# A change to a kernel

A Trainium2 kernel in raw Bass. Each change is traced through the code before it is run; then its result is given, and at the end why.

## The inputs

From the reference program:

~~~python
D_MODEL = 2048
BATCH = 1
SEQ = 256
DEPTH = 2
D_MIX = D_MODEL
GLA_HEADS = 4
GLA_DK = D_MIX // 16
GLA_DV = D_MIX // 8
GLA_GATE_RANK = 16
GLA_GATE_TAU = 16.0
GLA_CHUNK = 64
DSA_HEADS = 8
DSA_HEAD_DIM = 128
IDX_HEADS = 16
IDX_DIM = 64
DSA_TOPK_MAX = 256
DSA_Q_BLOCK = 64
ROPE_THETA = 500000.0
ROPE_FRACTION = 4
D_FF = 4 * D_MODEL
EPS = 1e-6
NEG_INF = -1e30
IN_SPLITS = (
    GLA_HEADS * GLA_DK,
    GLA_HEADS * GLA_DK,
    GLA_HEADS * GLA_DV,
    GLA_HEADS * GLA_DV,
    GLA_GATE_RANK,
    DSA_HEADS * DSA_HEAD_DIM,
    DSA_HEADS * DSA_HEAD_DIM,
    DSA_HEADS * DSA_HEAD_DIM,
    IDX_HEADS * IDX_DIM,
    IDX_DIM,
    IDX_HEADS,
)
D_IN = sum(IN_SPLITS)
kernel_name = "hybrid_gla_dsa_sandwich_trunk"
_drawn_inputs = setup_inputs
def setup_inputs(seed: int = 0) -> dict:
    key = jax.random.key(seed)
    ks = jax.random.split(key, 16)
    f32 = jnp.float32
    def gain(k, shape):
        return 1.0 + 0.02 * jax.random.normal(k, shape, f32)
    def dense(k, shape, fan_in):
        return jax.random.normal(k, shape, f32) * (fan_in ** -0.5)
    x = jax.random.normal(ks[0], (BATCH, SEQ, D_MODEL), f32)
    positions = jnp.broadcast_to(jnp.arange(SEQ, dtype=jnp.int32)[None, :], (BATCH, SEQ))
    return {
        "x": x,
        "positions": positions,
        "norm_mix_pre": gain(ks[1], (DEPTH, D_MODEL)),
        "w_in": dense(ks[2], (DEPTH, D_MODEL, D_IN), D_MODEL),
        "gla_wa2": dense(ks[3], (DEPTH, GLA_GATE_RANK, GLA_HEADS * GLA_DK), GLA_GATE_RANK),
        "gla_ba": 0.02 * jax.random.normal(ks[4], (DEPTH, GLA_HEADS * GLA_DK), f32),
        "gla_norm": gain(ks[5], (DEPTH, GLA_DV)),
        "w_out": dense(ks[6], (DEPTH, D_MIX, D_MODEL), D_MIX),
        "norm_mix_post": gain(ks[7], (DEPTH, D_MODEL)),
        "norm_ffn_pre": gain(ks[8], (DEPTH, D_MODEL)),
        "w_up": dense(ks[9], (DEPTH, D_MODEL, D_FF), D_MODEL),
        "w_down": dense(ks[10], (DEPTH, D_FF, D_MODEL), D_FF),
        "norm_ffn_post": gain(ks[11], (DEPTH, D_MODEL)),
    }
def setup_inputs(seed=0):
    import zlib
    import numpy as np
    out = dict(_drawn_inputs(seed))
    spreads = {}
    factors = {'gla_ba': 4.254}
    for name, (base, spread) in spreads.items():
        noise = np.random.default_rng([zlib.crc32(name.encode()), seed]).standard_normal(out[name].shape)
        drawn = base * np.exp(spread * noise) if base else spread * noise
        out[name] = jnp.asarray(drawn.astype(out[name].dtype))
    for name, factor in factors.items():
        out[name] = (out[name] * factor).astype(out[name].dtype)
    return out
~~~

## The kernel

This version passes the check below. Parts that the changes do not touch are left out, as marked.

~~~python
from contextlib import ExitStack
import numpy as np
import concourse.bass as bass
from concourse import mybir
from concourse.alu_op_type import AluOpType as ALU
F32 = mybir.dt.float32
F32R = mybir.dt.float32r
I32 = mybir.dt.int32
ACT = mybir.ActivationFunctionType
AX_X = mybir.AxisListType.X
P = 128
SEQ, D, DEPTH, D_FF = 256, 2048, 2, 8192
TT = SEQ // P
KT = D // P
GH, DK, DV, RANK, TAU, CHUNK = 4, 128, 256, 16, 16.0, 64
NCH = SEQ // CHUNK
AH, DH = 8, 128
# ... lines 18 to 29 left out
BLK = 1024
RAW, HIS, QB = 8, 4, 4
MISC_W = DI + IH
O_T, O_TOK, O_OUT, O_FFN = 1, 9, 15, 19
NQ, UP, DN = 4, 4, 4
OCTETS = O_FFN + NQ * (UP + DN)
# ... lines 36 to 39 left out
A_MISC, A_T, A_TOK, A_OUT, A_FFN = -1, 0, 8, 11, 13
PAIR_USES = A_FFN + NQ * (UP + DN // 2)
FILLS = [(name, i) for name, n in (
    ("norm1", 8), ("rb", 1), ("z", 2), ("iw", 1), ("log0", 4), ("log1", 8), ("sc0", 2), ("pt0", 2),
    ("sc1", 4), ("pv0", 2), ("pt1", 4), ("kd", 2), ("at", 1), ("pv1", 2), ("ds", 6), ("o", 4), ("ot", 4),
    ("norm2", 8)) for i in range(n)]
BANKS = 4
BANK, USES = {}, [0] * BANKS
for _i, _f in enumerate(FILLS):
    BANK[_f] = (_i % BANKS, USES[_i % BANKS])
    USES[_i % BANKS] += 1
PER = dict(gr_hi=1, gr_lo=1, ssq=10, ms=2, r0=5, rstd=2, y_hi=16, half=50, rot=52, scaled=1,
# ... lines 52 to 60 stand in the diff
def rope_constants():
    c = np.zeros((P, 4), np.float32)
    for col, dim in ((0, DH), (2, DI)):
        r = dim // ROPE_FRACTION
        inv = np.float32(ROPE_THETA) ** (-(np.arange(0, r, 2, dtype=np.float32) / np.float32(r)))
        for p in range(P):
            d = p % dim
            if d < r:
                c[p, col] = inv[d % (r // 2)]
                c[p, col + 1] = -1.0 if d < r // 2 else 1.0
# ... lines 71 to 73 left out
def trunk(nc, x, positions, norm_mix_pre, w_in, gla_wa2, gla_ba, gla_norm, w_out, norm_mix_post,
          norm_ffn_pre, w_up, w_down, norm_ffn_post, rope_c, out):
    with ExitStack() as ctx:
        top = [-(-nc.sbuf_base // 64) * 64]
        def place(name, shape, dt=F32, at=None):
            where = top[0] if at is None else at
            if at is None:
                top[0] += -(-int(np.prod(shape[1:])) * 4 // 32) * 32
            return nc.alloc_sbuf_tensor_at(name, shape, dt, offset=where)
        KB = 1024
# ... lines 84 to 91 left out
        U = top[0]
        u = place("u", [P, QT, 2 * SEQ], F32R)
        oT = place("oT", [P, KT, 2 * SEQ], F32R, at=U)
        probs = place("probs", [P, AH, SEQ], at=U)
# ... lines 96 to 104 left out
        facc = place("facc", [P, TT, D])
        dv = place("dv", [P, TT, AH * DH], at=FA)
        gv = place("gv", [P, TT, GH * DV], at=FA + 8 * KB)
        TS = top[0]
        ts = place("ts", [P, 32, SEQ])
        ptT = place("ptT", [P, AH, TT, P], at=TS)
        states = place("states", [P, NCH - 1, GH, DV], at=TS + 8 * KB)
        kd = place("kd", [P, TT, GH * DK], at=TS + 20 * KB)
        gpost = place("gpost", [P, D], at=TS)
        u2 = place("u2", [P, 2, 2, SEQ], at=TS + 8 * KB)
        gains_in = place("gains_in", [P, P], at=TS)
        gg = place("gg", [P, TT, GH * DV])
        misc = place("misc", [P, SEQ])
        GR = top[0]
        gr = place("gr", [P, SEQ])
        w_gr = place("w_gr", [P, KT, RANK], at=GR)
        ikz = place("ikz", [P, 2, SEQ])
        rot = place("rot", [P, 2, 2, SEQ])
# ... lines 123 to 129 stand in the diff
        score = place("score", [P, TT, SEQ])
        scr = place("scr", [P, 2, 2, SEQ])
        ZB = top[0]
        zb = place("zb", [P, GH, SEQ])
        gr_hi = place("gr_hi", [P, KT, RANK], F32R, at=ZB)
        gr_lo = place("gr_lo", [P, KT, RANK], F32R, at=ZB + KB)
        iw = place("iw", [P, TT, IH])
        top8 = place("top8", [P, TT, 8])
        decay = place("decay", [P, GH, NCH])
# ... lines 139 to 142 left out
        rc = place("rc", [P, 4])
        assert top[0] <= nc.sbuf_usable_end, top[0] - nc.sbuf_usable_end
        scr_gate = place("scr_gate", [P, TT, 2, 512], at=U)
        pos_i = place("pos_i", [P, SEQ], I32, at=U)
# ... lines 147 to 149 left out
        acc = ctx.enter_context(nc.psum_tensor("acc", [P, 4, 512], F32))
        work = ctx.enter_context(nc.psum_tensor("work", [P, BANKS, 512], F32))
        def sem(name):
            return ctx.enter_context(nc.semaphore(name))
        landed = [sem(f"landed{i}") for i in range(RAW)]
        block_done = sem("block_done")
        hi_done, lo_done = sem("hi_done"), sem("lo_done")
        acc_free = [sem(f"acc_free{i}") for i in range(2)]
        bank_ready = [sem(f"bank_ready{i}") for i in range(BANKS)]
        bank_free = [sem(f"bank_free{i}") for i in range(BANKS)]
        S = {n: sem("s_" + n) for n in PER}
        wa2_in, gnorm_in, gpost_in, w_gr_in = (sem(n) for n in ("wa2_in", "gnorm_in", "gpost_in", "w_gr_in"))
# ... lines 162 to 169 stand in the diff
        w_out_v = w_out.rearrange("l (k p) c -> p l k c", p=P)
        w_up_v = w_up.rearrange("l (k p) c -> p l k c", p=P)
        w_dn_v = w_down.rearrange("l (k p) c -> p l k c", p=P)
        def used_misc(ring, slot):
# ... lines 174 to 176 left out
        def pair_free(L, pair, use):
            return L * (PAIR_USES + pair) + (pair + use + 1)
        block = ctx.enter_context(nc.Block())
        @block.sync
        def _(sp):
            def load(slot, number, src, k, c):
                sp.wait_ge(block_done, number + 1)
                sp.dma_start(raw[:, slot, 0:k * c].rearrange("p (k c) -> p k c", k=k),
                             src.rearrange("p l k c -> p (l k) c")).then_inc(landed[slot], 16)
            def misc_quad(L, number, half):
                w = MISC_W if half else 512
                for j in range(half * QB, half * QB + QB):
                    load(j, number + j, w_in_v[:, bass.ds(L, 1), 2 * j:2 * j + 2, D_IN - w:D_IN], 2, w)
            def feature_octet(L, number, w, col):
                for j in range(RAW):
                    half, b = j // QB, j % QB
                    load(j, number + j, w[:, bass.ds(L, 1), 4 * b:4 * b + 4, bass.ds(col + 256 * half, 256)], 4, 256)
# ... lines 194 to 202 stand in the diff
                    .then_inc(landed[j], 16)
            with sp.Fori(0, DEPTH) as L:
                n0 = L * (8 * OCTETS)
                sp.dma_start(w_gr[:], w_in_v[:, bass.ds(L, 1), :, COL["gr"]:COL["gr"] + RANK]
                             .rearrange("p l k c -> p (l k) c")).then_inc(w_gr_in, 16)
                misc_quad(L, n0, 1)
                for g, name in enumerate(T_COLS):
                    with sp.Fori(0, 2) as i:
                        feature_octet(L, n0 + i * 8 + 8 * (O_T + 2 * g), w_in_v, i * 512 + COL[name])
                for g, name in enumerate(TOK_COLS):
                    with sp.Fori(0, 2) as i:
                        token_octet(L, n0 + i * 8 + 8 * (O_TOK + 2 * g), w_in_v, straight, i * 512 + COL[name])
                with sp.Fori(0, 4) as i:
                    token_octet(L, n0 + i * 8 + 8 * O_OUT, w_out_v, OUT_ROWS, i * 512)
                with sp.Fori(0, NQ) as q:
                    nq = n0 + q * (8 * (UP + DN)) + 8 * O_FFN
                    with sp.Fori(0, UP) as i:
                        feature_octet(L, nq + i * 8, w_up_v, q * (QT * P) + i * 512)
# ... lines 221 to 239 stand in the diff
            pool.memset(eps_c[:], EPS).then_inc(consts, 1)
            pool.memset(one_c[:], 1.0).then_inc(consts, 1)
# ... lines 242 to 252 stand in the diff
                def give(name):
                    got[name] += 1
                    return S[name], 1
                def ready(f):
                    b, n = BANK[f]
                    wait(bank_ready[b], L * USES[b] + n + 1)
                def row(src):
                    return src[bass.ds(L, 1)].rearrange("l c -> (l c)").partition_broadcast(P)
# ... lines 261 to 264 left out
                pool.dma_start(wa2[0:RANK, :], gla_wa2[bass.ds(L, 1)].rearrange("l r c -> (l r) c")) \
                    .then_inc(wa2_in, 16)
                pool.dma_start(gnorm[:], row(gla_norm)).then_inc(gnorm_in, 16)
                for t in range(TT):
                    wait(S["relu_used"], at("relu_used", 4 + 8 * t))
                    hide_future(t).then_inc(*give("causal"))
                for t in range(TT):
                    wait(S["masked"], at("masked", t + 1))
                    hide_future(t).then_inc(*give("allowed"))
                b_at, n_at = BANK["at", 0]
                wait(bank_free[b_at], L * USES[b_at] + n_at + 2)
                for c in range(2):
                    v = at_sb[c * CHUNK:(c + 1) * CHUNK].rearrange("p t g c -> p (t g) c")
                    pool.affine_select(out=v, in_=v, compare_op=ALU.is_ge, fill=0.0, base=0,
                                       pattern=[[0, TT * GH], [1, CHUNK]], channel_multiplier=-1) \
                        .then_inc(*give("at_masked"))
                ready(("pv1", 1))
                pool.dma_start(gpost[:], row(norm_mix_post)).then_inc(gpost_in, 16)
                wait(S["h_done"], at("h_done", NORM + 1))
                pool.dma_start(gpost[:], row(norm_ffn_post)).then_inc(gpost_in, 16)
                wait(S["h_done"], at("h_done", 2 * NORM + 1))
            for n in ("causal", "allowed", "at_masked"):
                assert got[n] == PER[n], (n, got[n])
        @block.scalar
        def _(act):
            got = dict.fromkeys(PER, 0)
            steps = [0]
            def split_hi(number, slot0, landed_n, n=BLK, blocks=range(QB)):
                for b in blocks:
# ... lines 294 to 300 stand in the diff
            act.wait_ge(set_dve, SET_DVE_ARGS)
# ... lines 302 to 308 stand in the diff
                def at(name, n):
                    return L * PER[name] + n
                def give(name):
                    got[name] += 1
                    return S[name], 1
                def step(a):
                    steps[0] += 1
                    a.then_inc(act_step, 1)
                    act.wait_ge(act_step, L * ACT_STEPS + steps[0])
                def split(o, half, i8=0, i16=0, n=BLK):
                    split_hi(n0 + i8 + (8 * o + half * QB), half * QB, l0 + i16 + 16 * (o + 1), n)
                def split_block(o, half, b, n=BLK):
                    split_hi(n0 + (8 * o + half * QB), half * QB, l0 + 16 * (o + 1), n, [b])
                def ready(f):
                    b, n = BANK[f]
                    act.wait_ge(bank_ready[b], L * USES[b] + n + 1)
                    return work[:, b, :]
                def taken(f):
                    return bank_free[BANK[f][0]], 1
                def rsqrt(src, cols, scale=1.0, bias=0.0):
                    step(act.activation(stat[:, 2, 0:cols], src, ACT.Ln, scale=scale, bias=bias))
                    act.activation(stat[:, 3, 0:cols], stat[:, 2, 0:cols], ACT.Exp, scale=-0.5) \
                        .then_inc(*give("r0"))
                def pre_norm():
                    for t in range(TT):
                        a = act.activation(facc[:, t, :], h[:, t, :], ACT.Square, accum_out=stat[:, 0, t:t + 1])
                    a.then_inc(*give("ssq"))
# ... lines 336 to 340 left out
                def y_hi(i, which, g0):
                    bank = ready((f"norm{which}", i))
                    for c in range(2):
                        k = 2 * i + c
                        a = act.activation(y[:, k, 0:SEQ], bank[:, c * SEQ:(c + 1) * SEQ], ACT.Copy,
                                           scale=gains[:, g0 + k:g0 + k + 1])
                    a.then_inc(*give("y_hi"))
                def block_squares(c, src, block):
                    for t in range(TT):
                        a = act.activation(y_scr[:, t, c], src[:, t, :], ACT.Square, accum_out=block(t))
                    return a
                def second_half(pair, number):
                    act.wait_ge(block_done, done(number))
                    act.activation(scr[:, pair], acc[:, 2 * pair:2 * pair + 2, SEQ:2 * SEQ], ACT.Copy) \
                        .then_inc(S["half"], 1)
                def token_out(j, dst):
                    act.wait_ge(block_done, done(n0 + (8 * (O_TOK + j) + RAW - 1)))
                    pair = j % 2
                    for t in range(TT):
                        a = act.activation(dst[:, t, :], acc[:, 2 * pair + t, :], ACT.Copy, scale=pre[:, 0, t:t + 1])
# ... lines 361 to 367 stand in the diff
                    y_hi(i, 1, 0)
                for b in range(QB - 1):
                    split_block(O_T, 0, b)
                act.wait_ge(block_done, done(n0 + (RAW - 1)))
                for i, rows in enumerate((MISC_W, RANK)):
                    act.activation(scr[0:rows, 0, i, :], acc[0:rows, 2 + i, SEQ:2 * SEQ], ACT.Copy) \
                        .then_inc(*give("half"))
                split_block(O_T, 0, QB - 1)
                def features(g):
                    with act.Fori(0, 2) as i:
                        o = O_T + 2 * g
                        for half in range(2):
                            split(o + half, 1 - half, i * 8, i * 16)
                            second_half(half, n0 + i * 8 + (8 * o + half * QB + QB - 1))
                act.wait_ge(S["h_done"], at("h_done", NORM))
                pre_norm()
                act.wait_ge(acc_free[1], pair_free(L, 1, A_MISC) + 1)
# ... lines 385 to 397 left out
                act.activation(zb[:], zb[:], ACT.Ln, bias=one_c[:, 0:1]).then_inc(*give("zl"))
                for n, f in enumerate([("log0", i) for i in range(4)] + [("log1", i) for i in range(8)]):
                    bank = ready(f)
                    if n >= BANKS:
                        act.wait_ge(S["relu_used"], at("relu_used", n - BANKS + 1))
                    act.activation(relus[:, n % BANKS, :], bank, ACT.Relu).then_inc(*taken(f))
                def exps(t):
                    act.wait_ge(S["negmax"], at("negmax", t + 1))
# ... lines 406 to 408 left out
                    e.then_inc(*give("expd"))
# ... lines 410 to 418 left out
                def attended(t):
                    for i in range(2):
                        k0 = KT // 2 + 4 * i
                        act.activation(oT[:, k0:k0 + 4, t * P:(t + 1) * P],
                                       ready((f"pv{t}", i)).rearrange("p (a q) -> p a q", q=P), ACT.Copy) \
                            .then_inc(*give("pv_hi"))
                def gate_exp(j):
                    act.wait_ge(acc_free[j], pair_free(L, j, A_TOK + 2) + 1)
# ... lines 427 to 429 left out
                    act.activation(v, v, ACT.Exp, scale=-1.0).then_inc(*give("gate_e"))
# ... lines 431 to 440 left out
                act.activation(za[:], zb[:], ACT.Exp, scale=1.0 / TAU).then_inc(*give("eb"))
                act.activation(kinv[:], zb[:], ACT.Exp, scale=-1.0 / TAU).then_inc(*give("enb"))
# ... lines 443 to 448 left out
                act.activation(za[:], za[:], ACT.Exp, scale=-1.0 / TAU).then_inc(*give("edec"))
# ... lines 450 to 457 left out
                split(O_TOK + 4, 1)
                split(O_TOK + 5, 0)
# ... lines 460 to 462 left out
                split(O_TOK + 5, 1)
                split(O_OUT, 0)
                token_out(5, gg[:, :, 512:1024])
                gate_exp(1)
                for t in range(TT):
                    for gp in range(2):
                        bank = ready(("o", 2 * t + gp))
                        for c in range(2):
                            g = t * GH + 2 * gp + c
                            a = act.activation(y_scr[:, 0, g * DV:(g + 1) * DV], bank[:, c * DV:(c + 1) * DV], ACT.Square,
                                               accum_out=stat[:, 0, g:g + 1])
# ... lines 474 to 492 stand in the diff
                    with act.Fori(0, UP) as i:
                        i8 = (i + q * (UP + DN)) * 8
                        for half in range(2):
                            split(O_FFN + half, 1 - half, i8, i8 * 2)
                            second_half(half, n0 + i8 + (8 * O_FFN + half * QB + QB - 1))
                            act.wait_ge(S["squared"], i * 2 + q * 8 + at("squared", 1 + half))
                            act.activation(u[:, bass.ds(i * 4 + 2 * half, 2), 0:SEQ], u2[:, half], ACT.Copy) \
                                .then_inc(S["u_hi"], 1)
                    if first:
                        act.wait_ge(S["h_done"], at("h_done", 2 * NORM))
                        pre_norm()
                    if not last:
                        with act.Fori(0, DN // 2) as i:
                            for j in range(2):
                                down(q, i, j)
                def down(q, i, j):
                    i8 = (i * 2 + q * (UP + DN)) * 8
                    split(O_FFN + UP + j, 1, i8, i8 * 2)
                    split(O_FFN + UP + j + 1, 0, i8, i8 * 2)
# ... lines 512 to 515 left out
                for j in range(DN):
                    down(NQ - 1, j // 2, j % 2)
                    act.wait_ge(acc_free[j % 2], pair_free(L, j % 2, PAIR_USES - DN // 2 + j // 2) + 1)
                    c = slice(512 * j, 512 * (j + 1))
                    block_squares(c, facc[:, :, c], lambda t: stat[:, 0, 4 * t + j:4 * t + j + 1]) \
                        .then_inc(*give("ssq"))
                post_norm(2)
                act.wait_ge(S["h_done"], at("h_done", 2 * NORM + 1))
            assert steps[0] == ACT_STEPS, steps
            for n in ("gr_hi", "y_hi", "r0", "zl", "eb", "enb", "edec", "expd", "pv_hi", "ossq",
                      "ot_hi", "gate_e"):
                assert got[n] == PER[n], (n, got[n])
        @block.tensor
        def _(pe):
            pe.wait_ge(consts, CONSTS)
# ... lines 531 to 538 stand in the diff
                    return L * PER[name] + n
                def need(name, n=None):
                    pe.wait_ge(S[name], at(name, PER[name] if n is None else n))
                def fill(f):
                    b, n = BANK[f]
                    pe.wait_ge(bank_free[b], L * USES[b] + n + 1)
                    return work[:, b, :]
# ... lines 546 to 550 left out
                def norm_transposes(which, chunks):
                    for i in chunks:
                        bank = fill((f"norm{which}", i))
                        pe.wait_ge(S["h_done"], at("h_done", (which - 1) * NORM + i + 1))
# ... lines 555 to 567 left out
                def feature_octet(number, uses, before=None):
                    for half in range(2):
                        pe.wait_ge(acc_free[half], uses + pair_free(L, half, 0))
# ... lines 571 to 582 left out
                def token_octet(number, pair, uses, xs, order, before=None):
                    pe.wait_ge(acc_free[pair], uses + pair_free(L, pair, 0))
# ... lines 585 to 600 left out
                for j in range(RAW):
                    norm_transposes(1, range(BANKS) if j == 0 else [j + BANKS - 1] if j + BANKS - 1 < NORM else [])
                    if j == 0:
                        need("gr_lo")
                        pe.wait_ge(acc_free[1], pair_free(L, 1, A_MISC))
                    taken(("norm1", j))
                    pe.wait_ge(lo_done, n0 + (j + 1))
# ... lines 608 to 692 left out
                for j in range(2):
                    pe.wait_ge(acc_free[j], pair_free(L, j, A_TOK + 1))
# ... lines 695 to 707 left out
                for n in range(NCH):
                    t, c = n // 2, n % 2
                    for g in range(GH):
                        col = (t * GH + g) * CHUNK
# ... lines 712 to 719 left out
                for j in range(2):
                    pe.wait_ge(acc_free[j], pair_free(L, j, A_TOK + 2))
                for t in range(TT):
                    taken(("kd", t))
                for n in range(NCH - 1):
                    t, rows = n // 2, slice((n % 2) * CHUNK, (n % 2 + 1) * CHUNK)
                    for gp in range(2):
# ... lines 727 to 731 left out
                        mm.then_inc(*filled(("ds", 2 * n + gp)))
# ... lines 733 to 737 left out
                for t in range(TT):
                    for gp in range(2):
                        bank = fill(("o", 2 * t + gp))
                        pe.sem_inc(pe_stood, 1)
# ... lines 742 to 794 left out
        def _(dve):
            got = dict.fromkeys(PER, 0)
# ... lines 797 to 803 left out
            def split_lo(number, slot0, n=BLK, blocks=range(QB)):
                for b in blocks:
                    dve.wait_ge(hi_done, number + (b + 1))
                    dve.tensor_tensor(lo[:, slot0 + b, 0:n], raw[:, slot0 + b, 0:n],
                                      hi[:, b, 0:n].bitcast(F32), ALU.subtract).then_inc(lo_done, 1)
            n_set = [0]
            def set_up(i):
# ... lines 811 to 819 stand in the diff
            set_up(dve.tensor_scalar(turns[:], angle[:], 1 / two_pi, magic, ALU.mult, ALU.add))
            set_up(dve.tensor_scalar(turns[:], turns[:], magic, None, ALU.subtract))
            for part in (c1, c2, c3):
                set_up(dve.scalar_tensor_tensor(angle[:], turns[:], -part, angle[:], ALU.mult, ALU.add))
            set_up(dve.tensor_scalar(angle[:], angle[:], below_pi, -below_pi, ALU.min, ALU.max))
# ... lines 825 to 836 stand in the diff
            with dve.Fori(0, DEPTH) as L:
                n0 = L * (8 * OCTETS)
                def at(name, n):
                    return L * PER[name] + n
                def need(name, n=None):
                    dve.wait_ge(S[name], at(name, PER[name] if n is None else n))
                def give(name):
                    got[name] += 1
                    return S[name], 1
                def step(i):
                    steps[0] += 1
                    i.then_inc(dve_step, 1)
# ... lines 849 to 856 stand in the diff
                    b, n = BANK[f]
                    dve.wait_ge(bank_ready[b], L * USES[b] + n + 1)
                    return work[:, b, :]
                def in_sbuf(f):
# ... lines 861 to 864 left out
                def newton(cols):
                    ms, r0, a, r = (stat[:, i, 0:cols] for i in (1, 3, 4, 5))
                    got["r0"] += 1
                    dve.wait_ge(S["r0"], at("r0", got["r0"]))
                    step(dve.scalar_tensor_tensor(a, ms, -0.5, r0, ALU.mult, ALU.mult))
                    step(dve.tensor_tensor(a, a, r0, ALU.mult))
                    step(dve.scalar_tensor_tensor(r, a, 1.5, r0, ALU.add, ALU.mult))
                def rstd_of(size, cols):
                    step(dve.tensor_scalar(stat[:, 1, 0:cols], stat[:, 0, 0:cols], 1.0 / size, EPS, ALU.mult, ALU.add))
                    newton(cols)
                def pre_norm(n):
# ... lines 876 to 880 left out
                    dve.tensor_scalar(pre[:, 2, :], r, float(DH ** -0.5), None, ALU.mult).then_inc(*give("rstd"))
                    dve.wait_ge(S["rstd"], at("rstd", got["rstd"]))
                    held()
                def update(i, which):
# ... lines 885 to 888 left out
                    v.then_inc(*give("h_done"))
# ... lines 890 to 898 left out
                def mean_squares():
                    step(dve.tensor_reduce(stat[:, 4, 0:TT], stat[:, 0, :].rearrange("p (t b) -> p t b", t=TT),
                                           AX_X, ALU.add))
                    dve.tensor_scalar(stat[:, 1, 0:TT], stat[:, 4, 0:TT], 1.0 / D, EPS, ALU.mult, ALU.add) \
                        .then_inc(*give("ms"))
                def weigh(dst, src):
                    return dve.tensor_tensor(dst, src[0], src[1].unsqueeze(1).to_broadcast([P, TT, 512]), ALU.mult)
                def rope(v, table, mask, count, dst):
# ... lines 907 to 914 left out
                    dve.tensor_tensor(v, v, cos, ALU.mult).then_inc(S["rot"], 1)
                    dve.wait_ge(S["rot"], count(3))
                    for d in dst[:-1]:
# ... lines 918 to 927 stand in the diff
                    if i >= NORM - QB:
                        split_block(0, 1, i - (NORM - QB), 2 * MISC_W)
                    y_lo(i, 1, 0)
                for b in range(QB - 1):
                    split_block(O_T, 0, b)
                for i, (rows, dst) in enumerate(((MISC_W, misc), (RANK, gr))):
                    dve.wait_ge(S["half"], at("half", i + 1))
                    v = dve.tensor_tensor(dst[0:rows, :], acc[0:rows, 2 + i, 0:SEQ], scr[0:rows, 0, i, :], ALU.add)
                v.then_inc(acc_free[1], 1)
                split_block(O_T, 0, QB - 1)
                def features(g):
                    with dve.Fori(0, 2) as i:
                        for half in range(2):
                            split(O_T + 2 * g + half, 1 - half, i * 8)
                            dve.wait_ge(S["half"], i * 2 + at("half", 3 + 4 * g + half))
                            v, dst = fresh[:, half], ts[:, bass.ds(i * 4 + (8 * g + 2 * half), 2), :]
                            dve.tensor_tensor(v, acc[:, 2 * half:2 * half + 2, 0:SEQ], scr[:, half], ALU.add) \
                                .then_inc(acc_free[half], 1)
                            dve.wait_ge(acc_free[half], i + pair_free(L, half, A_T + 2 * g + 1))
# ... lines 947 to 962 left out
                dve.tensor_tensor(gr[0:RANK, :], gr[0:RANK, :], rb[0:RANK, :], ALU.mult).then_inc(*give("scaled"))
# ... lines 964 to 975 left out
                dve.scalar_tensor_tensor(zb[:], za[:], -1.0, za[:], ALU.mult, ALU.max).then_inc(*give("zabs"))
                features(3)
                def sum_heads(t, i, n):
# ... lines 979 to 992 left out
                    v.then_inc(*give("relu_used"))
                    dve.wait_ge(S["relu_used"], at("relu_used", n + 1))
# ... lines 995 to 1005 left out
                def bias():
                    for t in range(TT):
                        s = score[:, t, 0:(t + 1) * P]
                        dve.tensor_scalar(s, s, 10 * NEG, NEG, ALU.is_gt, ALU.mult).then_inc(*give("masked"))
# ... lines 1010 to 1012 left out
                def softmax_in(t):
# ... lines 1014 to 1024 left out
                    dve.tensor_scalar(smax[:, 0, :], smax[:, 0, :], -1.0, None, ALU.mult).then_inc(*give("negmax"))
                def softmax_out(t):
# ... lines 1027 to 1030 left out
                    dve.tensor_tensor(v, v, smax[:, 2, :].unsqueeze(2).to_broadcast([P, AH, keys]), ALU.mult) \
                        .then_inc(*give("probs"))
# ... lines 1033 to 1062 left out
                v.then_inc(*give("zsc"))
# ... lines 1064 to 1069 left out
                dve.scalar_tensor_tensor(v, v, float(DK ** -0.5), za[:], ALU.mult, ALU.mult).then_inc(*give("gla_q"))
# ... lines 1071 to 1074 left out
                dve.tensor_tensor(zc, bc, bc[:, :, CHUNK - 1:CHUNK].to_broadcast([P, GH * NCH, CHUNK]), ALU.subtract) \
                    .then_inc(*give("edin"))
                need("enb")
                k = ts[:, T_GK:T_GK + GH, :]
                dve.tensor_tensor(kinv[:], kinv[:], k, ALU.mult).then_inc(*give("gla_kinv"))
# ... lines 1080 to 1084 left out
                dve.tensor_tensor(k, k, za[:], ALU.mult).then_inc(*give("gla_k"))
# ... lines 1086 to 1090 left out
                for n in range(NCH - 1):
                    for gp in range(2):
# ... lines 1093 to 1096 left out
                        else:
                            in_sbuf(("ds", 2 * (n - 1) + gp))
# ... lines 1099 to 1105 left out
                split(O_TOK + 5, 1)
                split(O_OUT, 0)
                gate(1)
                need("ossq")
                rstd_of(DV, TT * GH)
                for t in range(TT):
                    for gp in range(2):
                        f = ("o", 2 * t + gp)
                        for c in range(2):
                            g = 2 * gp + c
                            v = gg[:, t, g * DV:(g + 1) * DV]
# ... lines 1117 to 1145 stand in the diff
                        y_lo(i - 3, 2, KT)
                def quarter(q, first=False, last=False):
                    with dve.Fori(0, UP) as i:
                        i8 = (i + q * (UP + DN)) * 8
                        for half in range(2):
                            split(O_FFN + half, 1 - half, i8)
                            g = i * 2 + q * 8
                            dve.wait_ge(S["half"], g + at("half", 3 + 16 + half))
                            dve.tensor_tensor(u2[:, half], acc[:, 2 * half:2 * half + 2, 0:SEQ], scr[:, half], ALU.add) \
                                .then_inc(acc_free[half], 1)
                            dve.wait_ge(acc_free[half], i + q * (UP + DN // 2) + pair_free(L, half, A_FFN + 1))
# ... lines 1157 to 1159 left out
                            ut = bass.ds(i * 4 + 2 * half, 2)
# ... lines 1161 to 1164 left out
                    if not last:
                        with dve.Fori(0, DN // 2) as i:
                            for j in range(2):
                                down(q, i, j, first)
                def down(q, i, j, first=False):
# ... lines 1170 to 1176 stand in the diff
                        v = facc[:, t, bass.ds(i * 1024 + j * 512, 512)]
                        if first:
                            v = dve.tensor_scalar(v, a, r2, None, ALU.mult)
# ... lines 1180 to 1185 stand in the diff
                quarter(NQ - 1, last=True)
                dve.wait_ge(gpost_in, L * 32 + 32)
                for j in range(DN):
                    down(NQ - 1, j // 2, j % 2)
                    need("ssq", S_DOWN + j)
# ... lines 1191 to 1205 stand in the diff
def kernel(**inputs):
    import concourse.bacc as bacc
    from concourse.bass_utils import run_bass_kernel_spmd
    nc = bacc.Bacc("TRN2", target_bir_lowering=False, num_devices=1)
# ... lines 1210 to 1213 left out
    args.append(nc.dram_tensor("out", (1, SEQ, D), F32, kind="ExternalOutput").ap())
    trunk(nc, *args)
    return run_bass_kernel_spmd(nc, [arrays], core_ids=[0]).results[0]["out"]
~~~

## The check

Each version is built for the chip and then run in the instruction-level simulator with its race detector on. The run must end, and the outputs must be finite and agree with the reference within bounds. A version can fail by a data race, a semaphore race, a deadlock, NaN or inf, wrong values, a read of memory that it has not written, or a refusal by the build. The simulator fills memory that was never written with NaN and refuses most reads of bytes that still belong to an earlier tile. The race detector takes semaphore waits and drains, with what follows from them, as order. Queue order serves between TensorE's matmuls and transposes, except in the row-tile case below; on another engine it does not order a compute instruction's write after an earlier compute instruction's read, whatever the distance. It also counts as data races, when nothing orders them, two engines on one PSUM bank and 32-partition quadrant, reads included; two matmuls from different row tiles of one tiling mode into one bank and quadrant; and two Pool instructions in which different Q7 cores both read or both write the same 16 partitions, the cores being counted from each operand's start partition. A wait on an engine's compute instruction covers its earlier compute instructions. Most reads of SBUF or PSUM bytes last written under another tensor's name are refused, padding included.

## Change 1, to the kernel above

~~~diff
--- before.py
+++ after.py
@@ -52,9 +52,9 @@
            zabs=1, zl=1, zsc=1, eb=1, enb=1, edin=1, edec=1, gla_q=1, gla_kinv=1, gla_k=1, relu_used=12,
            causal=2, masked=2, allowed=2, negmax=2, expd=2, probs=2, pv_hi=4,
            at_masked=2, ossq=4, gate_e=2, ot_hi=4, summed=32, squared=32, u_hi=32, u_lo=32,
-           h_done=16, gains=1)
-DVE_STEPS, ACT_STEPS = 69, 10
-SET_DVE_ARGS = 12
+           h_done=16)
+DVE_STEPS, ACT_STEPS = 70, 10
+SET_DVE_ARGS, SET_DVE_GAINS = 11, 12
 NORM = 8
 S_PRE, S_OUT, S_PRE2, S_DOWN = 1, 2, 6, 7
 OUT_ROWS = [8, 10, 12, 14, 0, 2, 4, 6]
@@ -123,7 +123,7 @@
         rot_a, rot_i = rot[:, :, 0, :], rot[:, :, 1, :]
         ident = place("ident", [P, P])
         within = place("within", [P, SEQ])
-        gains_all = place("gains_all", [P, DEPTH * (2 * KT + GH)])
+        gains_all = place("gains_all", [P, (DEPTH + 1) * (2 * KT + GH)])
         gains = place("gains", [P, 2 * KT + GH])
         wa2 = place("wa2", [P, GH * DK])
         gnorm = place("gnorm", [P, DV])
@@ -162,8 +162,9 @@
         dve_step, act_step = sem("dve_step"), sem("act_step")
         weighed = sem("weighed")
         dve_stood, pool_stood, pe_stood = sem("dve_stood"), sem("pool_stood"), sem("pe_stood")
-        h_dma, gains_dma, rope_in, set_pool, consts, set_dve, set_act, set_pe, stored = (sem(n) for n in (
-            "h_dma", "gains_dma", "rope_in", "set_pool", "consts", "set_dve", "set_act", "set_pe", "stored"))
+        gains_dma, pos_in, rc_in, set_pool, consts, set_dve, set_act, set_pe, stored = (sem(n) for n in (
+            "gains_dma", "pos_in", "rc_in", "set_pool", "consts", "set_dve", "set_act", "set_pe", "stored"))
+        h_dma = [sem(f"h_dma{i}") for i in range(2)]
         GAINS_DMAS, CONSTS = 3, 5
         NG = 2 * KT + GH
         w_in_v = w_in.rearrange("l (k p) c -> p l k c", p=P)
@@ -194,9 +195,7 @@
             def token_octet(L, number, w, rows, col):
                 for j in range(RAW):
                     load(j, number + j, w[:, bass.ds(L, 1), bass.ds(rows[j], 2), bass.ds(col, 512)], 2, 512)
-            for row, src, n in ((0, norm_mix_pre, KT), (DEPTH * KT, norm_ffn_pre, KT), (2 * DEPTH * KT, gla_ba, GH)):
-                sp.dma_start(gains_in[row:row + DEPTH * n, :],
-                             src.rearrange("l (k p) -> (l k) p", p=P)).then_inc(gains_dma, 16)
+            sp.dma_start(rc[:], rope_c).then_inc(rc_in, 16)
             straight = [2 * b for b in range(RAW)]
             for j in range(QB):
                 sp.dma_start(used_misc(raw, j), w_in_v[:, 0, 2 * j:2 * j + 2, D_IN - MISC_W:D_IN]) \
@@ -221,19 +220,18 @@
                     with sp.Fori(0, DN) as i:
                         token_octet(L, nq + i * 8 + 8 * UP, w_dn_v, [q * QT + 2 * b for b in range(RAW)], i * 512)
                 misc_quad(L * -1 + (DEPTH - 1), n0 + 8 * OCTETS, 0)
-            for i in range(4):
-                c = slice(i * D // 4, (i + 1) * D // 4)
-                sp.wait_ge(S["h_done"], DEPTH * PER["h_done"] + 2 * (i + 1))
+            for i in range(NORM):
+                c = slice(i * D // NORM, (i + 1) * D // NORM)
+                sp.wait_ge(S["h_done"], DEPTH * PER["h_done"] + i + 1)
                 sp.dma_start(out[0].rearrange("(t p) d -> p t d", p=P)[:, :, c], h[:, :, c]).then_inc(stored, 16)
-            sp.wait_ge(stored, 4 * 16)
+            sp.wait_ge(stored, NORM * 16)
         @block.gpsimd
         def _(pool):
             got = dict.fromkeys(PER, 0)
             def wait(s, value):
                 pool.wait_ge(s, value)
                 pool.sem_inc(pool_stood, 1)
-            pool.dma_start(pos_i[:], positions[0].partition_broadcast(P)).then_inc(rope_in, 16)
-            pool.dma_start(rc[:], rope_c).then_inc(rope_in, 16)
+            pool.dma_start(pos_i[:], positions[0].partition_broadcast(P)).then_inc(pos_in, 16)
             pool.memset(ident[:], 0.0).then_inc(set_pool, 1)
             pool.memset(within[:], 1.0).then_inc(set_pool, 1)
             pool.memset(ikz[:], 0.0).then_inc(consts, 1)
@@ -242,11 +240,13 @@
             for s in acc_free + bank_free:
                 pool.sem_inc(s, 1)
             pool.sem_inc(block_done, RAW)
-            pool.sem_inc(S["h_done"], NORM)
             pool.wait_ge(set_pool, 2)
             pool.affine_select(out=ident[:], in_=ident[:], compare_op=ALU.not_equal, fill=1.0, base=0,
                                pattern=[[-1, P]], channel_multiplier=1).then_inc(consts, 1)
             pool.memset(within[:].rearrange("p (n c) -> p n c", c=CHUNK)[:, :, 0:1], 0.0).then_inc(consts, 1)
+            for i in range(2):
+                pool.wait_ge(h_dma[i], 16)
+                pool.sem_inc(S["h_done"], NORM // 2)
             with pool.Fori(0, DEPTH) as L:
                 def at(name, n):
                     return L * PER[name] + n
@@ -294,7 +294,12 @@
                     act.wait_ge(landed[slot0 + b], landed_n)
                     act.wait_ge(block_done, number + (b + 1 + RAW - HIS))
                     act.activation(hi[:, b, 0:n], raw[:, slot0 + b, 0:n], ACT.Copy).then_inc(hi_done, 1)
-            act.dma_start(h[:], x[0].rearrange("(t p) d -> p t d", p=P)).then_inc(h_dma, 16)
+            for row, src, n in ((0, norm_mix_pre, KT), (DEPTH * KT, norm_ffn_pre, KT), (2 * DEPTH * KT, gla_ba, GH)):
+                act.dma_start(gains_in[row:row + DEPTH * n, :],
+                              src.rearrange("l (k p) -> (l k) p", p=P)).then_inc(gains_dma, 16)
+            for i in range(2):
+                c = slice(i * D // 2, (i + 1) * D // 2)
+                act.dma_start(h[:, :, c], x[0].rearrange("(t p) d -> p t d", p=P)[:, :, c]).then_inc(h_dma[i], 16)
             for b in range(QB):
                 act.wait_ge(landed[b], 16)
                 act.activation(used_misc(hi, b), used_misc(raw, b), ACT.Copy).then_inc(hi_done, 1)
@@ -302,7 +307,6 @@
             for i, arg in ((1, angle), (0, co_angle)):
                 act.activation(rot[:, i], arg[:], ACT.Sin).then_inc(set_act, 1)
             act.wait_ge(consts, CONSTS)
-            act.wait_ge(h_dma, 16)
             act.preload_act_table_set("natural_log_exp_and_others")
             with act.Fori(0, DEPTH) as L:
                 n0, l0 = L * (8 * OCTETS), L * (16 * OCTETS)
@@ -361,7 +365,6 @@
                     a.then_inc(acc_free[pair], 1)
                 act.wait_ge(w_gr_in, L * 16 + 16)
                 act.activation(gr_hi[:], w_gr[:], ACT.Copy).then_inc(*give("gr_hi"))
-                act.wait_ge(S["gains"], at("gains", 1))
                 for i in range(NORM):
                     if i >= NORM - QB:
                         split_block(0, 1, i - (NORM - QB), 2 * MISC_W)
@@ -474,19 +477,23 @@
                         a.then_inc(*give("ossq"))
                 act.wait_ge(S["ossq"], at("ossq", PER["ossq"]))
                 rsqrt(stat[:, 0, 0:TT * GH], TT * GH, 1.0 / DV, eps_c[:, 0:1])
-                split(O_OUT, 1)
+                for b in range(QB - 1):
+                    split_block(O_OUT, 1, b)
                 for i in range(4):
                     act.activation(oT[:, 2 * i:2 * i + 2, 0:SEQ],
                                    ready(("ot", i)).rearrange("p (k q) -> p k q", q=SEQ), ACT.Copy) \
                         .then_inc(*give("ot_hi"))
+                split_block(O_OUT, 1, QB - 1)
                 for j in range(4):
                     if j:
                         split(O_OUT + j, 1)
-                    split(O_OUT + j + 1, 0)
+                    for b in range(QB if j < 3 else QB - 1):
+                        split_block(O_OUT + j + 1, 0, b)
                     act.wait_ge(block_done, done(n0 + (8 * (O_OUT + j) + RAW - 1)))
                     block_squares(slice(512 * j, 512 * (j + 1)), acc[:, 2 * (j % 2):2 * (j % 2) + 2, :],
                                   lambda t: stat[:, 0, 4 * t + j:4 * t + j + 1]).then_inc(*give("ssq"))
                 post_norm(1)
+                split_block(O_FFN, 0, QB - 1)
                 for i in range(NORM):
                     y_hi(i, 2, KT)
                 def quarter(q, first=False, last=False):
@@ -531,8 +538,7 @@
             pe.wait_ge(gains_dma, 16 * GAINS_DMAS)
             pe.transpose(work[:, 0, 0:DEPTH * NG], gains_in[0:DEPTH * NG, :], ident[0:DEPTH * NG, 0:DEPTH * NG]) \
                 .then_inc(set_pe, 1)
-            pe.wait_ge(set_dve, 1)
-            pe.wait_ge(h_dma, 16)
+            pe.wait_ge(set_dve, SET_DVE_GAINS)
             with pe.Fori(0, DEPTH) as L:
                 n0 = L * (8 * OCTETS)
                 def at(name, n):
@@ -811,9 +817,8 @@
                 n_set[0] += 1
                 i.then_inc(set_dve, 1)
                 dve.wait_ge(set_dve, n_set[0])
-            dve.wait_ge(set_pe, 1)
-            set_up(dve.tensor_copy(gains_all[:], work[:, 0, 0:DEPTH * NG]))
-            dve.wait_ge(rope_in, 32)
+            dve.wait_ge(pos_in, 16)
+            dve.wait_ge(rc_in, 16)
             set_up(dve.tensor_copy(pos_f[:], pos_i[:]))
             for i in range(2):
                 set_up(dve.tensor_scalar(angle[:, i], pos_f[:], rc[:, 2 * i:2 * i + 1], None, ALU.mult))
@@ -825,12 +830,20 @@
             set_up(dve.scalar_tensor_tensor(co_angle[:], angle[:], -1.0, angle[:], ALU.mult, ALU.max))
             set_up(dve.tensor_scalar(co_angle[:], co_angle[:], -1.0, np.pi / 2, ALU.mult, ALU.add))
             assert n_set[0] == SET_DVE_ARGS, n_set
+            dve.wait_ge(set_pe, 1)
+            for col, n in ((0, KT), (KT, KT), (2 * KT, GH)):
+                src = work[:, 0, DEPTH * col:DEPTH * (col + n)]
+                at = (DEPTH + 1) * col
+                dve.tensor_copy(gains_all[:, at:at + DEPTH * n], src)
+                dve.tensor_copy(gains_all[:, at + DEPTH * n:at + (DEPTH + 1) * n], src[:, 0:n])
+                v = dve.tensor_copy(gains[:, col:col + n], src[:, 0:n])
+            set_up(v)
+            assert n_set[0] == SET_DVE_GAINS, n_set
             for b in range(QB):
                 dve.wait_ge(hi_done, b + 1)
                 dve.tensor_tensor(used_misc(lo, b), used_misc(raw, b), used_misc(hi, b).bitcast(F32), ALU.subtract) \
                     .then_inc(lo_done, 1)
             dve.wait_ge(consts, CONSTS)
-            dve.wait_ge(h_dma, 16)
             dve.wait_ge(set_act, 2)
             for i in range(2):
                 set_up(dve.tensor_scalar(rot[:, 1, i], rot[:, 1, i], rc[:, 2 * i + 1:2 * i + 2], None, ALU.mult))
@@ -849,8 +862,8 @@
                     dve.wait_ge(dve_step, L * DVE_STEPS + steps[0])
                 def held():
                     dve.sem_inc(dve_stood, 1)
-                def split(o, half, i8=0, n=BLK):
-                    split_lo(n0 + i8 + (8 * o + half * QB), half * QB, n)
+                def split(o, half, i8=0, blocks=range(QB)):
+                    split_lo(n0 + i8 + (8 * o + half * QB), half * QB, blocks=blocks)
                 def split_block(o, half, b, n=BLK):
                     split_lo(n0 + (8 * o + half * QB), half * QB, n, [b])
                 def ready(f):
@@ -918,10 +931,6 @@
                         dve.tensor_tensor(d, v, sw, ALU.add)
                     dve.tensor_tensor(dst[-1], v, sw, ALU.add).then_inc(S["rot"], 1)
                     dve.wait_ge(S["rot"], count(4))
-                for col, n in ((0, KT), (KT, KT), (2 * KT, GH)):
-                    v = dve.tensor_copy(gains[:, col:col + n], gains_all[:, bass.ds(L * n + DEPTH * col, n)])
-                v.then_inc(*give("gains"))
-                dve.wait_ge(S["gains"], at("gains", 1))
                 need("gr_hi")
                 dve.tensor_tensor(gr_lo[:], w_gr[:], gr_hi[:].bitcast(F32), ALU.subtract).then_inc(*give("gr_lo"))
                 for i in range(NORM):
@@ -1117,29 +1126,37 @@
                             i = dve.scalar_tensor_tensor(v, work[:, BANK[f][0], c * DV:(c + 1) * DV],
                                                          stat[:, 5, t * GH + g:t * GH + g + 1], v, ALU.mult, ALU.mult)
                         i.then_inc(*taken(f))
-                split(O_OUT, 1)
+                for b in range(QB - 1):
+                    split_block(O_OUT, 1, b)
                 for i in range(4):
                     f = ("ot", i)
                     need("ot_hi", i + 1)
                     dve.tensor_tensor(oT[:, 2 * i:2 * i + 2, SEQ:2 * SEQ],
                                       work[:, BANK[f][0], :].rearrange("p (k q) -> p k q", q=SEQ),
                                       oT[:, 2 * i:2 * i + 2, 0:SEQ].bitcast(F32), ALU.subtract).then_inc(*taken(f))
+                split_block(O_OUT, 1, QB - 1)
                 for j in range(4):
                     if j:
                         split(O_OUT + j, 1)
-                    split(O_OUT + j + 1, 0)
+                    for b in range(QB if j < 3 else QB - 1):
+                        split_block(O_OUT + j + 1, 0, b)
                     need("ssq", S_OUT + j)
                     if j == 0:
                         dve.wait_ge(gpost_in, L * 32 + 16)
                     if j == 3:
                         mean_squares()
-                    c = slice(512 * j, 512 * (j + 1))
-                    weigh(facc[:, :, c], (acc[:, 2 * (j % 2):2 * (j % 2) + 2, :], gpost[:, c])) \
-                        .then_inc(acc_free[j % 2], 1)
-                for j in range(2):
-                    dve.wait_ge(acc_free[j], pair_free(L, j, A_FFN))
-                newton(TT)
+                        newton(TT)
+                    def weigh_block(j):
+                        c = slice(512 * j, 512 * (j + 1))
+                        weigh(facc[:, :, c], (acc[:, 2 * (j % 2):2 * (j % 2) + 2, :], gpost[:, c])) \
+                            .then_inc(acc_free[j % 2], 1)
+                        dve.wait_ge(acc_free[j % 2], pair_free(L, j % 2, A_OUT + j // 2) + 1)
+                    if j < 3:
+                        weigh_block(j)
                 for i in range(NORM + 3):
+                    if i == NORM - 2:
+                        weigh_block(3)
+                        split_block(O_FFN, 0, QB - 1)
                     if i < NORM:
                         update(i, 1)
                     if i >= 3:
@@ -1170,7 +1187,7 @@
                     i8 = (i * 2 + q * (UP + DN)) * 8
                     o = O_FFN + UP + j
                     split(o, 1, i8)
-                    split(o + 1, 0, i8)
+                    split(o + 1, 0, i8, blocks=range(QB - 1))
                     dve.wait_ge(block_done, done(i8 + (n0 + (8 * o + RAW - 1))))
                     for t in range(TT):
                         a, r2 = acc[:, 2 * j + t, :], pre[:, 1, t:t + 1]
@@ -1180,6 +1197,7 @@
                         else:
                             v = dve.scalar_tensor_tensor(v, a, r2, v, ALU.mult, ALU.add)
                     v.then_inc(acc_free[j], 1)
+                    split(o + 1, 0, i8, blocks=[QB - 1])
                 quarter(0, first=True)
                 with dve.Fori(1, NQ - 1) as q:
                     quarter(q)
@@ -1191,15 +1209,22 @@
                     if j == DN - 1:
                         mean_squares()
                     c = slice(512 * j, 512 * (j + 1))
-                    weigh(facc[:, :, c], (facc[:, :, c], gpost[:, c])).then_inc(weighed, 1)
+                    if j < DN - 1:
+                        weigh(facc[:, :, c], (facc[:, :, c], gpost[:, c])).then_inc(weighed, 1)
+                for col, n in ((0, KT), (KT, KT), (2 * KT, GH)):
+                    v = dve.tensor_copy(gains[:, col:col + n], gains_all[:, bass.ds(L * n + ((DEPTH + 1) * col + n), n)])
+                step(v)
                 newton(TT)
-                dve.wait_ge(weighed, L * DN + DN)
+                dve.wait_ge(weighed, L * DN + (DN - 1))
                 for i in range(NORM):
+                    if i == NORM - 2:
+                        weigh(facc[:, :, c], (facc[:, :, c], gpost[:, c])).then_inc(weighed, 1)
+                        dve.wait_ge(weighed, L * DN + DN)
                     update(i, 2)
                 dve.wait_ge(S["h_done"], at("h_done", 2 * NORM + NORM))
             assert steps[0] == DVE_STEPS, steps
             for n in ("ms", "r0", "rstd", "zabs", "scaled", "zsc", "edin", "gla_q", "gla_kinv", "gla_k",
-                      "relu_used", "masked", "negmax", "probs", "h_done", "gains", "gr_lo"):
+                      "relu_used", "masked", "negmax", "probs", "h_done", "gr_lo"):
                 assert got[n] == PER[n], (n, got[n])
 _INS = ["x", "positions", "norm_mix_pre", "w_in", "gla_wa2", "gla_ba", "gla_norm", "w_out", "norm_mix_post",
         "norm_ffn_pre", "w_up", "w_down", "norm_ffn_post"]
~~~

### Trace

1. Hunks in order.
 - PER loses `gains`; DVE_STEPS 69→70; SET_DVE_ARGS 12→11, and SET_DVE_GAINS=12 is new.
 - `gains_all` grows from 72 to 108 columns.
 - `rope_in` splits into `pos_in` and `rc_in`; `h_dma` becomes two semaphores.
 - The gains loads move to the ACT queue, and the `rc` load to the SP queue.
 - The store becomes 8 chunks of 256 columns.
 - Pool raises `h_done` in two steps of 4, after each `h_dma[i]`.
 - ACT loads `h` in halves and drops its waits on `h_dma` and `gains`.
 - ACT's splits are reordered around `ot_hi`, O_OUT and `post_norm(1)`.
 - PE waits for set_dve 12 and not for `h_dma`.
 - DVE set-up: gains copies now come after the angle and co_angle steps, with a third block duplicating layer 0.
 - DVE `split` takes blocks; the per-layer gains copy at the loop top is removed.
 - DVE O_OUT: `newton` moves into j == 3; `weigh_block(3)` and a split move into the update loop.
 - `down` splits its last block after the accumulate.
 - Layer end: gains are copied for the next layer, and the last weigh moves before update 6.

2. Set-up counts. Before the change, set_dve's 12 included the gains copy; without it the printed assert is 11, and one `set_up(v)` makes 12. ACT waits for 11 and needs only angle and co_angle. PE's transpose waits consts 5 and gains_dma 48. The five consts increments precede Pool's new `h_dma` waits, so nothing circles. DVE waits set_pe 1 before reading `work[:, 0, ...]`, and PE waits set_dve 12 before filling bank 0 again. Closed.

3. Gains indices. KT=16, GH=4, DEPTH=2. PSUM columns are 0:32, 32:64 and 64:72. `at` is 0, 48 and 96, and each region holds layer 0, layer 1, layer 0. At the layer end the offset is `L * n + ((DEPTH + 1) * col + n)`: L=0 gives layer 1, and L=1 gives the copy of layer 0, inside 108 columns. All bytes are written under `gains_all`. Could the new write of `gains` pass a reader? ACT's `y_hi` is followed by DVE's `y_lo` and the whole FFN, with many waits between. The next reads follow `bank_ready` of norm1, filled after an `h_done` that follows `step(v)`'s wait. Steps rise by one, matching 70. Closed.

4. `h` loading. DMA half 0 (columns 0–1023) sets h_dma[0]=16, and Pool then adds 4. PE's norm1 transpose i waits `at("h_done", i + 1)`, so waits 1..4 need half 0 and 5..8 need half 1. ACT's first read of `h` is behind `at("h_done", NORM)` = 8. DVE first touches `h` in `update`, far behind these. Increments by DVE cannot precede Pool's, since they depend on all norm1 fills. Each half has its own semaphore, which the Trainium skill's DMA page asks for. Closed.

5. Final store. After two layers h_done = 8+32 = 40. SP waits 32+i+1, so 33..40, one per 256-column update; the eight increments are one per `update(i, 2)` of the last layer. `stored` reaches 128. Closed.

6. ACT and DVE split order. O_OUT half 1 runs blocks 0–2, then `ot_hi`, then block 3, on both engines. At j=3, O_FFN half 0 runs blocks 0–2, and block 3 later on both, so hi_done and lo_done keep one numbering. hi block 3 of O_FFN needs block 7 of O_OUT+3 done, which ACT has already waited for. PE's exact place for the `ot` transposes is left out; no printed line makes them wait for block 7.

7. Accumulator waits. For j=0..3, `pair_free(L, j % 2, A_OUT + j // 2) + 1` gives, at j=3, L=0: (1+12+1)+1 = 15, equal to the old `pair_free(L, 1, A_FFN)` = 1+13+1 = 15. Could holding pair 1 until i=6 stall `y_lo(0)` at i=3? The printed `feature_octet` waits acc_free per half, starting with half 0, freed by j=2. The lines between are left out; nothing printed makes norm2 wait for pair 1.

8. Who else touches what `weigh_block(3)` reads? It reads acc pair 1, which is fenced by `need("ssq", S_OUT + 3)`, and `gpost[:, 1536:2048]`. `gpost` has one buffer, at TS, and Pool loads it twice per layer:
 `pool.dma_start(gpost[:], row(norm_mix_post)).then_inc(gpost_in, 16)`
 `wait(S["h_done"], at("h_done", NORM + 1))`
 `pool.dma_start(gpost[:], row(norm_ffn_post)).then_inc(gpost_in, 16)`
 The diff leaves these lines alone. Question: does h_done 9 still imply that all mix-post weighs are over?

9. By hand for L=0. h_done is 8 from Pool. In the old code four weighs and the acc_free waits stood before `update(0, 1)`, so 9 implied that they were done. In the new code j=0,1,2 weigh and wait, and j=3 does only `mean_squares()` and `newton(TT)`. Loop i=0: `update(0, 1)` ends with `v.then_inc(*give("h_done"))`, making it 9, and Pool's wait opens; its DMA writes all 2048 columns of `gpost`. Updates 1..5 follow. At i=6 = NORM-2, `weigh_block(3)` reads `gpost[:, 1536:2048]`.

10. Is there any order between that DMA and the read? DVE's next wait on `gpost_in` is `dve.wait_ge(gpost_in, L * 32 + 32)`, in the FFN, well after i=6. Between update 0 and i=6 DVE waits only for ACT's and PE's y work, none of it derived from this DMA. In the other direction, Pool waits only for 9, which precedes the read. The skill's DMA page makes the completion semaphore the ordering a DMA offers, and nobody waits on it here. Write and read of the same bytes are therefore unordered, in layer 0 and again in layer 1 (h_done 25). If the transfer lands first, columns 1536–2047 are also weighted by the wrong gain.

11. The matching delay at the layer end: the weigh for j=3 at i=6 of `update(i, 2)`. h_done 17 releases Pool, but its next `gpost` load waits `ready(("pv1", 1))` of the next layer, which depends on later DVE work. That one is closed.

12. `down`: the last block's lo comes after the accumulate and is issued before the next `down` or `quarter`, so numbering holds. ACT's hi of it does not wait for DVE's accumulate. Closed.

13. Weighing. Set-up, gains rotation, `h` halves and stores hold. The moved `weigh_block(3)` leaves the `gpost` reload released by h_done 9 with no order against its read; this stands on every schedule, in both layers. The forecast is a data race on `gpost`, ahead of any value comparison.

Verdict before the run: it fails with a data race (chance of passing: 4 in 100).

### Result

The version failed with a data race.

~~~text
RaceCondition: Single-core race (core 0)
READ(gpost_73) without proper synchronization with prior op WRITE(gpost_73) that updates gpost_in to 32, but this READ only waited on gpost_in >= 16. The prior op is SDMA packets on SWDGE queue 0 (qPoolDynamic) engines 0,1,2,3,4,5,6,7,8,9,10,11,12,13,14,15 (#4 on engine 0).
Prior Instruction I-1238 :  PL DMACopy out=[dt.float32@gpost_73_set:[[2048, 128], [1, 2048]], R64[Pool_bcreg0_lo:Pool_bcreg0_hi]] in=[dt.float32@in_norm_ffn_post_set:R[Pool_tmp_1231][[0, 128], [1, 2048]], R64[Pool_bcreg0_lo:Pool_bcreg0_hi]] queue=qPoolDynamic mode=Copy oob_is_err=True cce_op=AluOpType.bypass single_packet=False ant_dge_precooked=False  update:S[gpost_in]+=16
Current Instruction I-8246 : DVE TensorTensor out=[dt.float32@facc_66_set+1536:[[4096, 128], [2048, 2], [1, 512]]] in=[dt.float32@acc_set+1024:[[2048, 128], [1, 1024]], dt.float32@gpost_73_set+1536:[[2048, 128], [0, 2], [1, 512]]] op=AluOpType.mult  update:S[acc_free1]++1
  Fi
~~~

## Trying a fix

Steps 8 to 10 found this: I-1238 is Pool's `norm_ffn_post` load, raising `gpost_in` to 32; I-8246 is `weigh_block(3)` reading `gpost_73_set+1536`. The repair must release that load after the delayed read; moving Pool's wait keeps the intended delay.

~~~diff
--- before.py
+++ after.py
@@ -281,5 +281,5 @@
                 ready(("pv1", 1))
                 pool.dma_start(gpost[:], row(norm_mix_post)).then_inc(gpost_in, 16)
-                wait(S["h_done"], at("h_done", NORM + 1))
+                wait(S["h_done"], at("h_done", 2 * NORM - 1))
                 pool.dma_start(gpost[:], row(norm_ffn_post)).then_inc(gpost_in, 16)
                 wait(S["h_done"], at("h_done", 2 * NORM + 1))
~~~

The wait becomes 15 in layer 0 and 31 in layer 1, first reached by `update(6, 1)`, which follows `weigh_block(3)` and its `acc_free` wait. No wait is added or removed, and DVE asks for `gpost_in` 32 only in the last quarter, so no circle appears. The remaining risk is a fault hidden behind this one, perhaps in the moved splits, the left-out PE lines or the gains rotation. Chance of passing: 86 in 100.

The patched version passed the check.

The run confirms that the moved wait ends the race and that the splits, `gains` copies and `h` halves pass with it; the patched version was not run on a chip. The patch cures the fault. The reload can no longer overlap updates 1 to 6 of `update(i, 1)`. For updates 1 to 5 that is forced, since `weigh_block(3)` must read `gpost` first and stands after them; only the order after update 6 is more than the read needs. Pool could instead wait for the increment of `acc_free[1]` that `weigh_block(3)` itself makes, at count `pair_free(L, 1, A_OUT + 1) + 1` (not run).

## Why change 1 failed

Before the change all four weighs and their `acc_free` waits stood ahead of `update(0, 1)`, so its increment of `h_done` proved `gpost` free. After the change the count 9 came before the read in `weigh_block(3)`. By the Trainium skill's DMA page the completion semaphore is what orders a DMA before a later access, and DVE had waited only for the earlier load's 16. Here the read needs the old bytes, so the order has to run the other way: Pool's wait before it issues the reload must be opened only after the read, and that is what the patch restores. A chip would be exposed too: if the reload lands first, columns 1536 to 2047 take the wrong gain (not run).

The trace in hindsight. Steps 8 to 10 decided it: they found the unmoved wait and placed the delayed read after the count that opens it; these steps hold. The recount agrees: 15 on both sides in step 7, 72 to 108 columns, store waits of 33 to 40, and 17 against the later `pv1` wait in step 11. Steps 6 and 7 rest partly on left-out PE lines. The patched version keeps the moved splits, the `gains` rotation and the halved `h` loads and passes, which settles those doubts for the simulator.

To carry over. When a read of a reloaded buffer is moved later on its engine, find the semaphore count that releases the reload and check that it is still reached only after the moved read.
